# A change to a kernel

A Trainium2 kernel in raw Bass. Each change is traced through the code before it is run; then its result is given, and at the end why.

## The inputs

From the reference program:

~~~python
D_MODEL = 1024
BATCH = 1
SEQ = 256
DEPTH = 2
HEAD_DIM = 64
N_HEADS = D_MODEL // HEAD_DIM
D_FF = 4 * D_MODEL
DECAY_LORA = 64
AAA_LORA = 64
GATE_LORA = 160
N_SHIFT_MIX = 6
BLOCK_Q = 128
N_A_LAYERS = DEPTH // 2
N_B_LAYERS = DEPTH - N_A_LAYERS
NORM_EPS = 1e-6
GN_EPS = 64e-5
N_MIXERS = 2
NEG = -1e30
D_FF_2 = 4 * D_MODEL
RET_HEADS = 4
RET_DK = D_MODEL // RET_HEADS
RET_DV = 2 * RET_DK
RET_CHUNK = 128
RET_THETA = 10000.0
RET_IN = 2 * RET_HEADS * RET_DK + 2 * RET_HEADS * RET_DV
MOBA_HEADS = 8
MOBA_DH = D_MODEL // MOBA_HEADS
MOBA_BLOCK = 256
MOBA_TOPK = 3
MOBA_QCHUNK = 8
ROPE_THETA = 500000.0
ROPE_DIM = MOBA_DH // 4
MOBA_IN = 3 * MOBA_HEADS * MOBA_DH
_drawn_inputs = setup_inputs
def setup_inputs(seed=0):
    out = dict(first_inputs(seed))
    for name, value in second_inputs(seed + 1).items():
        if name != "x":
            out[name + "_2"] = value
    return out
def setup_inputs(seed=0):
    import zlib
    import numpy as np
    out = dict(_drawn_inputs(seed))
    spreads = {}
    factors = {'rwkv_w1': 8.0,
     'rwkv_w2': 8.0,
     'rwkv_a0': 2.977,
     'rwkv_a1': 3.052,
     'rwkv_a2': 3.171,
     'rwkv_k_k': 4.025,
     'rwkv_lnx_w': 2.787,
     'rwkv_lnx_b': 5.155,
     'kv_norm_g': 2.99,
     'k_norm_g': 5.84,
     'attn_norm_g': 5.918,
     'q_norm_g': 6.089,
     'ln_mlp_post_1_2': 2.787,
     'ln_mix_post_1_2': 2.904}
    for name, (base, spread) in spreads.items():
        noise = np.random.default_rng([zlib.crc32(name.encode()), seed]).standard_normal(out[name].shape)
        drawn = base * np.exp(spread * noise) if base else spread * noise
        out[name] = __import__('jax').numpy.asarray(drawn.astype(out[name].dtype))
    for name, factor in factors.items():
        out[name] = (out[name] * factor).astype(out[name].dtype)
    return out
~~~

## The kernel

This version passes the check below. Parts that the changes do not touch are left out, as marked.

~~~python
from contextlib import ExitStack
import numpy as np
import concourse.bass as bass
from concourse import mybir
F32 = mybir.dt.float32
F32R = mybir.dt.float32r
ACT = mybir.ActivationFunctionType
ALU = mybir.AluOpType
AXX = mybir.AxisListType.X
P = 128
D = 1024
T = 256
# ... lines 13 to 15 left out
RAW_RING, SPLIT_RING = 4, 2
UK, UN = 4, 512
# ... lines 18 to 26 left out
GEMMS = [("k", 8, 2), ("v", 8, 2), ("r", 8, 2), ("rwo", 8, 2), ("mlp0", 0, 0),
         ("fk", 8, 2), ("fq", 8, 2), ("fv", 8, 2), ("fo", 8, 2), ("mlp1", 0, 0),
         ("rq", 8, 2), ("rk", 8, 2), ("rv", 8, 4), ("rg", 8, 4), ("reo", 16, 2), ("mlp2", 0, 0),
         ("mq", 8, 2), ("mk", 8, 2), ("mv", 8, 2), ("mo", 8, 2), ("mlp3", 0, 0)]
READER = {"r": "act", "k": "act", "v": "act", "rwo": "sum", "fk": "act", "fv": "act", "fq": "act",
          "fo": "sum", "rq": "dve", "rk": "dve", "rv": "act", "rg": "act", "reo": "sum",
# ... lines 33 to 35 left out
def plan():
    u0, chunk0, u, g = {}, {}, 0, 0
    readers = []
    for name, kt, nn in GEMMS:
        u0[name], chunk0[name] = u, g
        if kt == 0:
            u += MLP_UNITS
            continue
        readers += [READER[name]] * nn
        u += nn * kt // UK
# ... lines 46 to 51 left out
U0, CHUNK0, READ_COUNT, UNITS = plan()
VECS = ["rwkv_norm_g", "mu0", "mu1", "mu2", "mu3", "mu4", "mu5", "w0", "a0", "k_k", "k_a", "r_k",
# ... lines 54 to 56 left out
TURNS = [("rwkv", "rwkv_norm_g", 8, True, 0), ("rwo", None, 8, False, 0), ("mlp0", "mlp_norm_g0", 8, True, 0),
         ("kv", "kv_norm_g", 8, True, 0), ("attn", "attn_norm_g", 8, False, 1), ("fo", None, 8, False, 0),
# ... lines 59 to 75 left out
BY_K = ("rwo", "fo", "mo")
# ... lines 77 to 121 left out
def build(nc, a, out):
    with ExitStack() as ctx:
# ... lines 124 to 128 left out
        raw = sb("raw", [P, RAW_RING, UK, UN])
        whi = sb("whi", [P, SPLIT_RING, UK, UN], F32R)
        wlo = sb("wlo", [P, SPLIT_RING, UK, UN], F32R)
# ... lines 132 to 201 left out
        M2 = [at(14592, 4, 3, P), raw[:, 2].rearrange("p k n -> p (k n)")[:, UN:4 * UN].rearrange(
# ... lines 203 to 210 left out
        BONUS = raw[:, 2].rearrange("p k (a t) -> p (k a) t", a=2)
        YQS = [raw[:, 2, 0], raw[:, 2, 0]] + [at(10496, UN)] * 2
        LNROW = raw[:, 3].rearrange("p (i k) n -> p i (k n)", i=2)
# ... lines 214 to 235 left out
        raw_landed = [sem(f"raw_landed{i}") for i in range(RAW_RING)]
        hi_done, lo_done, unit_used = sem("hi_done"), sem("lo_done"), sem("unit_used")
# ... lines 238 to 294 left out
        def raw_full(u):
            return 16 * (u // RAW_RING + 1)
        @block.sync
        def _(sp):
            def load_unit(name, u, row):
                if u >= RAW_RING:
                    sp.wait_ge(lo_done, 2 * (u - RAW_RING + 1))
                sp.dma_start(raw[:, u % RAW_RING].rearrange("p k n -> p (k n)"), a["w_" + name][row])\
                    .then_inc(raw_landed[u % RAW_RING], 16)
# ... lines 304 to 325 left out
            for name, kt, nn in GEMMS:
                if kt:
                    for i in range(nn * kt // UK):
# ... lines 329 to 335 left out
                    continue
# ... lines 337 to 345 left out
        def _(act):
            done = [0]
            def hi_unit(u):
                act.wait_ge(raw_landed[u % RAW_RING], raw_full(u))
                for e in range(2):
                    ks = slice(e * UK // 2, (e + 1) * UK // 2)
                    if u >= SPLIT_RING:
                        act.wait_ge(unit_used, 2 * (u - SPLIT_RING) + e + 1)
                    high, full = whi[:, u % SPLIT_RING, ks], raw[:, u % RAW_RING, ks]
# ... lines 355 to 357 left out
                    act.activation(high, full, ACT.Copy).then_inc(hi_done, 1)
            def hi_upto(n):
                while done[0] < min(n, UNITS):
                    hi_unit(done[0])
                    done[0] += 1
# ... lines 363 to 388 left out
            def turn_hi(name, banks=None):
                i = TI[name]
                _, g, kt, _, half = TURNS[i]
                for b in banks or range(kt // 2):
# ... lines 393 to 396 left out
                    if g is None:
                        x = turn_slot(name, b)
                        act.activation(XH[:, x:x + 2], src, ACT.Copy).then_inc(turned_hi, 1)
                        continue
# ... lines 401 to 404 left out
            def read_chunk(name, n, put, ahead=False):
                g, kt = CHUNK0[name] + n, dict((q[0], q[1]) for q in GEMMS)[name]
                ue = U0[name] + (n + 1) * kt // UK
# ... lines 408 to 494 left out
            def head_exp(a0, h, L, E):
                act.wait_ge(maxed, a0 + h + 1)
                if h >= 2:
                    act.wait_ge(e_turned, a0 + h - 1)
# ... lines 499 to 504 left out
            def attention(a0, heads, L, E, PT, ring, name):
                for h in range(1, heads + 1):
                    if 2 <= h < heads:
                        head_exp(a0, h, L, E)
                    if h >= 1:
                        g = h - 1
                        act.wait_ge(e_turned, a0 + g + 1)
                        if g >= ring:
                            act.wait_ge(av_prod, a0 + g - ring + 1)
# ... lines 514 to 572 left out
            low_rank_out(1, aT, "a0")
# ... lines 574 to 725 left out
            hi_upto(U0["fo"] + 1)
# ... lines 727 to 729 left out
            attention(0, NH, fL, fE, fPT, 4, "fo")
            turn_hi("fo", (0, 1))
            hi_upto(U0["fo"] + 3)
            turn_hi("fo", (2, 3))
            hi_upto(U0["fo"] + 4 + 1)
            turn_hi("mlp1", (0, 1))
            hi_upto(U0["fo"] + 4 + 2)
# ... lines 737 to 821 left out
        def _(dve):
            done = [0]
# ... lines 824 to 828 left out
            def lo_unit(u):
                for e in range(2):
                    ks = slice(e * UK // 2, (e + 1) * UK // 2)
                    dve.wait_ge(hi_done, 2 * u + e + 1)
                    low, full = wlo[:, u % SPLIT_RING, ks], raw[:, u % RAW_RING, ks]
                    high = whi[:, u % SPLIT_RING, ks].bitcast(F32)
                    if rope_unit(u):
                        dve.tensor_tensor(rope_halves(low, 0), rope_apart(full, 0), rope_halves(high, 0), ALU.subtract)
                        low, full, high = rope_halves(low, 1), rope_apart(full, 1), rope_halves(high, 1)
                    dve.tensor_tensor(low, full, high, ALU.subtract).then_inc(lo_done, 1)
            def lo_upto(n):
                while done[0] < min(n, UNITS):
                    lo_unit(done[0])
                    done[0] += 1
            def stats(name):
# ... lines 844 to 854 left out
                elif name in ("mlp2", "mlp3"):
# ... lines 856 to 871 left out
            def turn_lo(name, banks=None):
                i = TI[name]
                _, g, kt, _, half = TURNS[i]
                for b in banks or range(kt // 2):
# ... lines 876 to 878 left out
                    if g is None:
                        dve.tensor_tensor(XL[:, k:k + 2], src, XH[:, k:k + 2].bitcast(F32), ALU.subtract)\
                            .then_inc(turned_lo, 1)
                        continue
                    for j in range(2):
                        ins = dve.scalar_tensor_tensor(XL[:, k + j], src[:, j], gain(g, 2 * b + j),
                                                       XH[:, k + j].bitcast(F32), ALU.mult, ALU.subtract)
# ... lines 886 to 897 left out
            def mlp(i, after):
# ... lines 899 to 906 left out
                def hidden_lo(t):
                    dve.wait_ge(h_hi, t0 + t + 1)
                    dve.tensor_tensor(XL[:, KT + t % 8], HID[:, t % 4], XH[:, KT + t % 8].bitcast(F32), ALU.subtract)\
                        .then_inc(h_lo, 1)
                lo_upto(b + 2)
                for j in range(MLP_STEPS):
# ... lines 913 to 919 left out
                    for f in range(UK):
# ... lines 921 to 938 left out
            def post_norm(i, ue, bank0, row):
                if i % 2 == 0:
                    dve.wait_ge(post_in, 16 * (i + 2))
                order = squares_order(i)
                def gained(n, m):
                    if n == 0 and i in (1, 2):
                        dve.wait_ge(unit_used, 2 * (ue - 1))
                    else:
                        dve.wait_ge(pss_done, 4 * i + order.index((n, m)) + 1)
                    dve.tensor_tensor(PTMP[:, n, m], psum[bank0 + 2 * n + m][:, :], POST[:, row, n * UN:(n + 1) * UN],
                                      ALU.mult).then_inc(ptmp_done, 1)
                lo_upto(ue)
                for m in range(MT):
                    gained(0, m)
                if i < 3:
                    lo_upto(ue + 1)
                for m in range(MT):
                    dve.wait_ge(pss_done, 4 * i + order.index((0, m)) + 1)
                    dve.scalar_tensor_tensor(post_ms[:, m:m + 1], post_ss[:, m, 0:1], 1.0 / D,
                                             norm_w[:, m:m + 1] if i % 2 else eps_col, ALU.mult, ALU.add)\
                        .then_inc(pms_done, 1)
                    gained(1, m)
                    dve.wait_ge(psd_done, 2 * i + m + 1)
                    step(dve.reciprocal(post_rstd[:, m:m + 1], post_sd[:, m:m + 1]))
                    dve.wait_ge(ptmp_done, 4 * i + 3 + m)
                    if m and i < 3:
                        for h, signal in enumerate((first_columns, residual)):
                            s = slice(h * T, (h + 1) * T)
                            dve.scalar_tensor_tensor(X[:, m, s], PTMP[:, 0, m, s], post_rstd[:, m:m + 1], X[:, m, s],
                                                     ALU.mult, ALU.add).then_inc(signal, 1)
                        x = X[:, m, UN:D]
                        dve.scalar_tensor_tensor(x, PTMP[:, 1, m], post_rstd[:, m:m + 1], x, ALU.mult, ALU.add)\
                            .then_inc(residual, 1)
                        continue
                    for n in range(2):
                        x = X[:, m, n * UN:(n + 1) * UN]
                        dve.scalar_tensor_tensor(x, PTMP[:, n, m], post_rstd[:, m:m + 1], x, ALU.mult, ALU.add)\
                            .then_inc(residual, 1)
            def head_means(i, scale, eps):
                r, bank = (rn, 2) if i == 0 else (frn, 4)
                dve.wait_ge(sums_ready, i + 1)
                dve.tensor_scalar(r, psum[bank][:, 0:T], scale, eps, ALU.mult, ALU.add).then_inc(sums_ms, 1)
            def head_inverses(i):
                r = rn if i == 0 else frn
                dve.wait_ge(sums_sd, i + 1)
                if i == 0:
                    step(dve.tensor_scalar(r, r, 1e-12, None, ALU.max))
                dve.reciprocal(r, r).then_inc(rn_ready, 1)
            def head_sums(i, scale, eps):
                head_means(i, scale, eps)
                head_inverses(i)
            def att_norm(a0, g, dh, O):
                per = 512 // (MT * dh)
                h0, h1 = g * per, (g + 1) * per
                dve.wait_ge(expd, a0 + h1)
                s = att_sum[:, h0:h1]
                step(dve.reciprocal(s, s))
                dve.wait_ge(av_prod, a0 + h1)
                src = psum[6 + g % 2][:, :].rearrange("p (h m d) -> p m h d", h=per, m=MT)
                for m in range(MT):
                    ins = dve.tensor_tensor(
                        O[:, m, h0 * dh:h1 * dh].rearrange("p (h d) -> p h d", h=per), src[:, m],
                        s[:, :, m:m + 1].broadcast_to((P, per, dh)), ALU.mult)
                ins.then_inc(att_out, 1)
# ... lines 1003 to 1010 stand in the diff
                            dve.wait_ge(expd, a0 + h - 1)
                        dve.scalar_tensor_tensor(L[:, h % 2], psum[h % 2][:, 0:384], scale, CAUSAL,
                                                 ALU.mult, ALU.add).then_inc(masked, 1)
                        dve.wait_ge(masked, a0 + h + 1)
                        for m in range(MT):
                            c0, c1 = (0, P) if m == 0 else (P, 3 * P)
                            ins = dve.tensor_reduce(att_nmax[:, h % 4, m:m + 1], L[:, h % 2, c0:c1], AXX, ALU.max,
                                                    negate=True)
                        ins.then_inc(maxed, 1)
                    g = h - 4
                    if 0 <= g < heads - 1 and g % per == per - 1:
# ... lines 1022 to 1027 stand in the diff
            dve.memset(gn_eps, GN_EPS).then_inc(eps_ready, 1)
            norm_first()
            def mix_tiles(order, mu, ks):
                for k in ks:
                    ins = dve.scalar_tensor_tensor(XM[order % 2][:, k], xxT[:, k], gain(f"mu{mu}", k), hT[:, k],
                                                   ALU.mult, ALU.add)
                return ins
            def mix(order, mu):
                mix_tiles(order, mu, range(KT)).then_inc(mixed, 1)
            def mix_to_lo(j, order, half):
                dve.wait_ge(mix_hi, j)
                s = slice(half * KT, (half + 1) * KT)
                dve.tensor_tensor(XL[:, s], XM[order % 2], XH[:, s].bitcast(F32), ALU.subtract).then_inc(mix_lo, 1)
            def first_to_lo(b):
                dve.wait_ge(first_hi, b + 1)
                s = slice(2 * b, 2 * b + 2)
                dve.tensor_tensor(XL[:, s], XM[0][:, s], XH[:, s].bitcast(F32), ALU.subtract).then_inc(first_lo, 1)
            for b in range(4):
                s = slice(2 * b, 2 * b + 2)
                dve.wait_ge(hT_ready, b + 1)
                dve.tensor_tensor(xxT[:, s, 1:T], hT[:, s, 0:T - 1], hT[:, s, 1:T], ALU.subtract)
                dve.tensor_scalar(xxT[:, s, 0:1], hT[:, s, 0:1], -1.0, None, ALU.mult).then_inc(differences, 1)
                dve.wait_ge(differences, b + 1)
                mix_tiles(0, 2, range(2 * b, 2 * b + 2)).then_inc(first_mixed, 1)
                if b == 0:
                    lo_upto(1)
                    first_to_lo(0)
                if b == 2:
                    first_to_lo(1)
                    lo_upto(2)
                    first_to_lo(2)
            first_to_lo(3)
            mix_tiles(1, 1, range(2))
            lo_upto(3)
            mix_tiles(1, 1, range(2, KT)).then_inc(mixed, 1)
            dve.wait_ge(first_lo, 4)
            lo_upto(4)
            mix(2, 3)
            dve.wait_ge(rate_weighted, 1)
            dve.tensor_tensor(XA, XA, hT, ALU.add).then_inc(mixed, 1)
            mix_to_lo(1, 2, 1)
            lo_upto(5)
            dve.wait_ge(mix_lo, 1)
            mix(4, 0)
            lo_upto(6)
            dve.wait_ge(lora1, 2)
            mix(5, 5)
            mix_to_lo(2, 4, 0)
            lo_upto(7)
            dve.wait_ge(acc_read["act"], READ_COUNT[CHUNK0["k"] + 1][1])
            dve.tensor_scalar(key_rest, vecs[:, VECS.index("k_a"), :], -1.0, 1.0, ALU.mult, ALU.add).then_inc(rest_ready, 1)
            for p in range(KT):
                ins = dve.tensor_scalar(KKR[:, p], kT[:, p], gain("k_k", p), None, ALU.mult)
            ins.then_inc(prepared, 1)
            dve.wait_ge(lora2, 4)
            head_means(0, 1.0, 0.0)
            lo_upto(8)
            dve.wait_ge(mix_lo, 2)
            dve.wait_ge(lw_ready, 1)
            dve.memset(Lx[:, :, 0:1], 0.0)
            step(dve.memset(ones, 1.0))
            lw16 = lwT.rearrange("p k (c t) -> p (k c) t", c=2)
            for q in range(2 * KT):
                ins = dve.tensor_tensor_scan(Lx[:, q, 1:LW], ones, lw16[:, q], 0.0, ALU.mult, ALU.add)
# ... lines 1092 to 1095 left out
            step(dve.tensor_tensor(state_scale, Lc[:, :, 0, P], mid2[:, :, 0], ALU.subtract))
            step(dve.tensor_tensor(state_scale, state_scale, mid2[:, :, 1], ALU.add))
            dve.tensor_tensor(Lx, Lx, mids.broadcast_to((P, 2 * KT, LW)), ALU.subtract).then_inc(centred, 1)
# ... lines 1099 to 1144 left out
            def level(c, i, work):
                rows = slice(0, P if i < 4 else HD)
                for q in range(2):
# ... lines 1148 to 1150 left out
                    dve.tensor_tensor(ti, ti, psum[INVERSE_BANK[q]][rows, :], ALU.subtract).then_inc(inv_doubled, 1)
                    if i == 4:
                        dve.wait_ge(step_prod, 2 * c + q + 1)
                        tt = flat(TT_[:, q])
                        dve.tensor_tensor(tt, tt, psum[STEP_BANK[q]][:, :], ALU.subtract).then_inc(last_doubled, 1)
# ... lines 1156 to 1181 left out
            def group_norm(r, part):
# ... lines 1183 to 1187 left out
                elif part == 1:
                    dve.scalar_tensor_tensor(y, gn_sum.unsqueeze(2).broadcast_to((P, 8, HD)), -1.0 / HD, y, ALU.mult,
                                             ALU.add).then_inc(y_centred, 1)
                elif part == 2:
                    dve.wait_ge(y_squared, r + 1)
                    dve.tensor_reduce(gn_var, YQS[r].rearrange("p (h d) -> p h d", h=8), AXX, ALU.add).then_inc(gn_ms, 1)
                elif part == 3:
# ... lines 1195 to 1197 left out
                elif part == 4:
# ... lines 1199 to 1204 left out
            def first_work(i):
# ... lines 1206 to 1209 left out
                for q in {2: (0,), 4: (1,)}.get(i, ()):
                    dve.wait_ge(rho_ready, q + 1)
                    dve.wait_ge(kappa_ready, 1)
                    dve.wait_ge(lo_done, 2 * (U0["rwo"]))
# ... lines 1214 to 1256 left out
            dve.tensor_tensor(WFL, wf.rearrange("p k n -> p (k n)"), WFH.bitcast(F32), ALU.subtract).then_inc(wf_lo, 1)
# ... lines 1258 to 1293 left out
            step(dve.scalar_tensor_tensor(fz[0:NH, :], fz[0:NH, :], 0.0, fl[0:NH, :], ALU.min, ALU.subtract))
# ... lines 1295 to 1302 left out
            attention(0, NH, 1.0 / 8, fL, fCAUSAL, HD, fO, "fo")
            residual_chunks("fo", "mlp1")
# ... lines 1305 to 1315 left out
            for i, (name, dst) in enumerate((("rq", rQ), ("rk", rK))):
                for n in range(2):
# ... lines 1318 to 1321 left out
                    for j in range(2):
# ... lines 1323 to 1328 left out
                        dve.tensor_tensor(dst[:, h, 0], rA[s][:, 0], rB[s][:, 1], ALU.subtract)
# ... lines 1330 to 1421 left out
        def _(pool):
# ... lines 1423 to 1434 left out
                            pool.wait_ge(half_prod, 10 * c + 2 * (i - 2) + q + 1)
                        pool.tensor_tensor(MBM[c][i % 2][:, q].rearrange("p f h s -> p (f h) s"),
                                           MB[:, q].rearrange("p f h s -> p (f h) s"),
                                           masks[:, 2 + i:3 + i].broadcast_to((P, KT, HD)), ALU.mult)\
                            .then_inc(level_masked, 1)
            def gate(r):
                c, cols, n = r // 2, slice((r % 2) * UN, (r % 2 + 1) * UN), 3 * r
                v, gt = V[:, c, cols], G[:, c, cols]
                w = W[:, cols] if c else v
                bs = bonus[:, c * NH + (r % 2) * 8:c * NH + (r % 2) * 8 + 8]
                if c == 0:
                    pool.wait_ge(y_prod, 2 * r + 2)
                    pool.wait_ge(state_prod, 2 * r + 2)
                if r:
                    pool.wait_ge(half_prod, 20)
                pool.tensor_tensor(w.rearrange("p (h d) -> p h d", h=8), v.rearrange("p (h d) -> p h d", h=8),
                                   bs.unsqueeze(2).broadcast_to((P, 8, HD)), ALU.mult).then_inc(pool_step, 1)
                pool.wait_ge(pool_step, n + 1)
                pool.tensor_tensor(w, w, LNROW[:, 1, cols], ALU.add).then_inc(pool_step, 1)
                pool.wait_ge(pool_step, n + 2)
                pool.tensor_tensor(w, w, gt, ALU.mult).then_inc(pool_step, 1)
                pool.wait_ge(pool_step, n + 3)
                pool.tensor_tensor(gt, gt, LNROW[:, 0, cols], ALU.mult).then_inc(gate_ready, 1)
            def zero_tail(c):
                pool.wait_ge(p1_prod, 2 * c + 2)
                pool.wait_ge(t22_ready, 2 * c + 2)
                pool.memset(TT_[LOW].rearrange("p q f h s -> p (q f h s)"), 0.0).then_inc(tail_zeroed, 1)
            pool.wait_ge(kappa_ready, 1)
            level_masks(0)
            pool.wait_ge(level_masked, 8)
            pool.wait_ge(rho_ready, 2)
            pool.memset(M2[0][HD:P, :, :, 0:HD].rearrange("p h b t -> p (h b) t"), 0.0).then_inc(cleared, 1)
            pool.wait_ge(lo_done, 2 * (U0["rwo"]))
            for i in range(2):
                pool.dma_start(LNROW[:, i], a[ROWS[i]].partition_broadcast(P)).then_inc(lnrow_in, 16)
            zero_tail(0)
            pool.wait_ge(bonus_sum, 1)
            pool.memset(M2[1][HD:P, :, :, 0:HD].rearrange("p h b t -> p (h b) t"), 0.0).then_inc(cleared, 1)
            pool.wait_ge(lnrow_in, 32)
            gate(0)
            level_masks(1)
            gate(1)
            pool.wait_ge(gate_ready, 2)
            zero_tail(1)
            pool.wait_ge(tail_zeroed, 2)
            gate(2)
            gate(3)
            pool.wait_ge(gate_ready, 4)
            pool.wait_ge(h_lo, 4 * MLP_STEPS)
            pool.dma_start(wf.rearrange("p k n -> p (k n)"), a["wf"]).then_inc(fox_in, 16)
            pool.dma_start(fbias[0:NH, :], a["f_bias"]).then_inc(fox_in, 16)
            pool.dma_start(fCAUSAL, a["causal"]).then_inc(fox_in, 16)
            pool.dma_start(SPREAD.rearrange("p k f -> p (k f)"), a["head_spread"]).then_inc(spread_in, 16)
            pool.memset(fKP, 0.0).then_inc(zeroed, 1)
            pool.wait_ge(zeroed, 1)
            pool.wait_ge(negc_ready, 1)
            for f in range(2):
                pool.dma_start(fKP[HD * (1 - f):HD * (1 - f) + 1, f:NH:2, :], negc[8 * f:8 * f + 8, :])\
                    .then_inc(bias_in, 16)
            for f in (1, 0):
                if f:
                    pool.wait_ge(sums_ready, 3)
                else:
# ... lines 1498 to 1503 stand in the diff
            for i in range(2):
                pool.dma_start(POST[:, i], a[ROWS[2 + i]].partition_broadcast(P)).then_inc(post_in, 16)
            pool.wait_ge(h_lo, 12 * MLP_STEPS)
            for n, dst in (("rope_cos", mCOS), ("rope_sin", mSIN), ("causal", mCAUSAL)):
                pool.dma_start(dst, a[n]).then_inc(moba_in, 16)
            pool.memset(at(2976, 2 * 2 * T)[0:ROPE_2.stop], 0.0).then_inc(rope_zeroed, 1)
            pool.wait_ge(residual, 24)
            for i in range(2):
                pool.dma_start(POST[:, i], a[ROWS[4 + i]].partition_broadcast(P)).then_inc(post_in, 16)
        @block.tensor
        def _(pe):
            def turn(name, src, banks=None):
                i = TI[name]
                kt = TURNS[i][2]
                for b in banks or range(kt // 2):
                    if name == "reo" and b in (2, 3):
                        pe.wait_ge(turned_lo, SPLIT0[i] + b - 1)
                    if name == "reo" and b in (6, 7):
                        pe.wait_ge(turned_lo, SPLIT0[i] + b - 3)
                    for j in range(2):
                        for m in range(MT):
                            k = 2 * b + j
                            ins = pe.transpose(psum[turn_bank(name, b)][:, j * T + m * P:j * T + (m + 1) * P],
                                               src[:, m, k * P:(k + 1) * P], ident[:, :])
                    ins.then_inc(turned, 1)
            def turn_first():
                for f in range(2):
                    pe.wait_ge(xn_ready, f + 1)
                    pe.wait_ge(xn_act, f + 1)
                    turn("rwkv", XN, (2 * f, 2 * f + 1))
            def feed(name, f):
                pe.wait_ge(residual, RESIDUALS[name] - 2 * (1 - f))
                turn(name, X, (2 * f, 2 * f + 1))
            def feed_by_rows(name):
                for m in range(MT):
                    if m == 0:
                        pe.wait_ge(residual, RESIDUALS[name] - 2)
                    for b in range(2):
                        if m and b == 0:
                            pe.wait_ge(first_columns, FEEDS.index(name) - 5)
                        if m and b:
                            pe.wait_ge(residual, RESIDUALS[name] - 1)
                        for j in range(2):
                            k = 2 * b + j
                            ins = pe.transpose(psum[turn_bank(name, b)][:, j * T + m * P:j * T + (m + 1) * P],
                                               X[:, m, k * P:(k + 1) * P], ident[:, :])
                        if m:
                            ins.then_inc(turned, 1)
                feed(name, 1)
            def spread_row(col, bank, c0, rows):
                for m in range(MT):
                    ins = pe.matmul(psum[bank][0:rows, c0 + m * P:c0 + (m + 1) * P],
                                    col[:, m:m + 1].broadcast_to((P, rows)), ident[:, :], start=(m == 0), stop=(m == 1))
                return ins
            def passes(out_, x, w, xs, ws, start, stop_=False):
                (xh, xl), (wh, wl) = x, w
                pe.matmul(out_, xh[xs], wh[ws], start=start, stop=False)
                pe.matmul(out_, xh[xs], wl[ws], start=False, stop=False)
                return pe.matmul(out_, xl[xs], wh[ws], start=False, stop=stop_)
            def pair_by_parts(parts, b, tiles):
                high, low = parts
                high(b)
                for o, wh, wl, x, first, _ in tiles:
# ... lines 1567 to 1575 left out
            def chunk(name, n, form, half=0, kts=KT, ready=None, by_rows=False, mids=(), parts=None):
# ... lines 1577 to 1580 left out
                for kg in range(kts // UK):
                    u = U0[name] + n * (kts // UK) + kg
                    for first_kt, work in mids:
                        if first_kt == kg * UK:
                            work()
                    s = u % SPLIT_RING
                    for k in range(UK):
                        kt = kg * UK + k
# ... lines 1589 to 1593 left out
                        if by_rows and kg == kts // UK - 1:
                            break
                        if parts:
                            if k % 2 == 0:
                                pe.wait_ge(lo_done, 2 * u + k // 2 + 1)
                                pair_by_parts(parts, kt // 2, [
                                    (psum[(g % 2) * 2 + f // 2][:, (f % 2) * T:(f % 2 + 1) * T],
                                     whi[:, s, k + e, f * P:(f + 1) * P], wlo[:, s, k + e, f * P:(f + 1) * P],
                                     kt + e, kt + e == 0 and f % 2 == 0, kt + e == kts - 1 and f % 2 == 1)
                                    for e in range(2) for f in range(UK)]).then_inc(unit_used, 1)
                            continue
                        if k % 2 == 0:
                            pe.wait_ge(lo_done, 2 * u + k // 2 + 1)
                        first, last = kt == 0, kt == kts - 1
                        x = (half * KT + kt) % (2 * KT)
                        if form == "token":
                            for m in range(MT):
                                ins = passes(psum[(g % 2) * 2 + m][:, :], (XH, XL), (whi, wlo),
                                             (slice(None), x, slice(m * P, (m + 1) * P)),
                                             (slice(None), s, k), first, last)
                        else:
                            for f in range(UK):
                                o = psum[(g % 2) * 2 + f // 2][:, (f % 2) * T:(f % 2 + 1) * T]
                                ins = passes(o, (whi, wlo), (XH, XL),
# ... lines 1618 to 1621 left out
                    if by_rows and kg == kts // UK - 1:
                        pe.wait_ge(lo_done, 2 * u + 2)
                        for m in range(MT):
                            for k in range(UK):
                                x = (half * KT + kg * UK + k) % (2 * KT)
                                ins = passes(psum[(g % 2) * 2 + m][:, :], (XH, XL), (whi, wlo),
                                             (slice(None), x, slice(m * P, (m + 1) * P)),
                                             (slice(None), s, k), False, k == UK - 1)
# ... lines 1630 to 1636 left out
            def mlp(i, after):
                b, name, t0 = U0[f"mlp{i}"], f"mlp{i}", 4 * MLP_STEPS * i
                def up(u, j, kg):
                    for k2 in range(0, UK, 2):
                        kt = kg * UK + k2
                        pe.wait_ge(lo_done, 2 * u + k2 // 2 + 1)
                        if j == 0 and kt == 0 and i >= 2:
                            pe.wait_ge(turned_hi, SPLIT0[TI[name]] + 1)
                            w = [(psum[up_bank(f)], whi[:, u % SPLIT_RING, e, f * P:(f + 1) * P],
                                  wlo[:, u % SPLIT_RING, e, f * P:(f + 1) * P], e) for e in range(2) for f in range(UK)]
# ... lines 1647 to 1658 left out
                            continue
                        if j == 0:
                            pe.wait_ge(turned_lo, SPLIT0[TI[name]] + kt // 2 + 1)
                        for f in range(UK):
# ... lines 1663 to 1669 left out
                            for e in range(2):
                                pe.matmul(bank[:, :], whi[:, u % SPLIT_RING, k2 + e, cols],
                                          XHL[:, kt + e].rearrange("p h t -> p (h t)"), start=(kt + e == 0), stop=False)
                            for e in range(2):
                                ins = pe.matmul(bank[:, 0:T], wlo[:, u % SPLIT_RING, k2 + e, cols], XH[:, kt + e],
                                                start=False, stop=(kt + e == KT - 1))
                            if f == UK - 1:
                                ins.then_inc(unit_used, 1)
                            elif kt + 2 == KT:
                                ins.then_inc(up_done, 1)
                def down(u, n, j):
# ... lines 1681 to 1684 left out
                    for q in range(UK * MT):
                        k, m = (q % UK, q // UK) if by_rows else (q // MT, q % MT)
                        if m == 0 and k % 2 == 0:
                            pe.wait_ge(lo_done, 2 * u + k // 2 + 1)
                        if end and n == 1 and after and q == UK:
                            feed(after, 0)
                        ins = passes(psum[2 + 2 * n + m][:, :], (XH, XL), (whi, wlo),
                                     (slice(None), KT + 4 * (j % 2) + k, slice(m * P, (m + 1) * P)),
                                     (slice(None), u % SPLIT_RING, k), j == 0 and k == 0, end and k == UK - 1)
                        if by_rows and q == UK - 1:
                            ins.then_inc(half_done, 1)
                        if not by_rows and m and k % 2:
                            ins.then_inc(unit_used, 1)
                    if by_rows:
                        ins.then_inc(unit_used, 2)
                for j in range(MLP_STEPS):
                    ua = b + (4 * j - 2 if j else 0)
                    up(ua, j, 0)
                    up(ua + 1, j, 1)
                    if j:
                        down(ua + 2, 0, j - 1)
                        down(ua + 3, 1, j - 1)
                for n in range(2):
                    down(b + MLP_UNITS - 2 + n, n, MLP_STEPS - 1)
            def head_sums(i, sq):
                pe.wait_ge(sq_ready, i + 1)
                for p in range(KT):
                    q, j = p // 4, p % 4
                    ins = pe.matmul(psum[4 if i else 2][32 * j:32 * j + 32, 0:T], keep["head_window"][:, 14 - 2 * q:46 - 2 * q],
                                    sq[:, p], start=(q == 0), stop=(q == 1 and i == 0))
                if i:
                    pe.wait_ge(rstd_done, NORM0[TI["kv"]] + 1)
                    for m in range(MT):
                        ins = pe.matmul(psum[4][:, m * P:(m + 1) * P], norm_w[:, m:m + 1].broadcast_to((P, P)),
                                        ident[:, :], start=False, stop=(m == 1))
                ins.then_inc(sums_ready, 1)
            def head_spread(i, r):
                pe.wait_ge(rn_ready, i + 1)
                pe.wait_ge(spread_in, 16 if i == 0 else 32)
                for p in range(KT):
                    q, j = p // 4, p % 4
                    rows = slice(32 * j, 32 * j + 32)
                    ins = pe.matmul(psum[4 + j][:, q * T:(q + 1) * T], (SPREAD if i else SPREAD0)[rows, p], r[rows],
                                    start=(q == 0), stop=(q == 1))
                    if q:
                        ins.then_inc(rn_spread, 1)
            def head_logits(a0, h, q_of, k_of):
                if h >= 2:
                    pe.wait_ge(masked, a0 + h - 1)
                for m in range(MT):
                    c0, n = (0, P) if m == 0 else (P, T)
                    ins = pe.matmul(psum[h % 2][:, c0:c0 + n], q_of(h)[:, m * P:(m + 1) * P], k_of(h)[:, 0:n],
                                    start=(m == 0), stop=(m == 1))
                ins.then_inc(logits, 1)
            def attention(a0, heads, dh, q_of, k_of, E, PT, V_, name, O):
                per = 512 // (MT * dh)
                def values(g):
                    pe.wait_ge(pt_ready, a0 + g + 1)
                    if g % per == 0 and g // per >= 2:
                        pe.wait_ge(att_out, a0 // 4 + g // per - 1)
                    o = psum[6 + (g // per) % 2][:, (g % per) * MT * dh:(g % per + 1) * MT * dh]
                    v = V_[:, :, g * dh:(g + 1) * dh]
                    pt = PT[:, g % (4 if dh < P else 2)]
                    for q, (m, ks, first) in enumerate(((0, 0, g % per == 0), (1, 0, False), (1, 1, False))):
                        for t in range(0, P, dh):
                            ins = pe.matmul(o[t:t + dh, m * dh:(m + 1) * dh], pt[:, q * P + t:q * P + t + dh],
                                            v[:, ks], start=first, stop=(q == 2 and g % per == per - 1))
                    ins.then_inc(av_prod, 1)
# ... lines 1753 to 1758 stand in the diff
                            pe.wait_ge(acc_read["act"], READ_COUNT[CHUNK0["mv" if a0 else "fv"] + 1][1])
                        pe.wait_ge(expd, a0 + g + 1)
                        if g >= 2:
                            pe.wait_ge(pt_ready, a0 + g - 1)
                        for s in range(3):
                            ins = pe.transpose(psum[probabilities_bank(g)][:, s * P:(s + 1) * P], E[:, g % 2, s * P:(s + 1) * P],
                                               ident[:, :])
                        ins.then_inc(e_turned, 1)
                    if h == heads + 1:
# ... lines 1768 to 1773 stand in the diff
                        values(g - 1)
                        values(g)
            def att_last(a0, name, O):
                def ahead():
                    pe.wait_ge(att_out, a0 // 4 + 3)
                    turn(name, O, (2,))
                    pe.wait_ge(att_out, a0 // 4 + 4)
                    turn(name, O, (3,))
                return ahead
            pe.wait_ge(ident_in, 16)
            turn_first()
            def decay_and_rate():
                for k in range(KT):
                    for q, (w, x) in enumerate(((w1s, XM[1]), (a1s, XA))):
                        ins = pe.matmul(psum[4][q * LORA:(q + 1) * LORA, 0:T], w[:, k], x[:, k], start=(k == 0),
                                        stop=(k == KT - 1))
                        if k == KT - 1:
                            ins.then_inc(lora1, 1)
            def gate_in():
                for k in range(KT):
                    pe.matmul(psum[0][:, 0:T], g1s[:, k, 0:P], XM[1][:, k], start=(k == 0), stop=(k == KT - 1))
                for k in range(KT):
                    for q in range(4):
                        ins = pe.matmul(psum[1][q * QUARTER:(q + 1) * QUARTER, 0:HD], g1s[:, k, P:GATE],
                                        XM[1][:, k, q * HD:(q + 1) * HD], start=(k == 0), stop=(k == KT - 1))
                ins.then_inc(lora1, 1)
            chunk("k", 0, "feature", 0, parts=(lambda b: pe.wait_ge(first_hi, b + 1), lambda b: pe.wait_ge(first_lo, b + 1)))
            pe.wait_ge(lora_in, 16 * 16)
            chunk("k", 1, "feature", 0)
            pe.wait_ge(mixed, 3)
            decay_and_rate()
            chunk("v", 0, "token", 1, ready=lambda b: pe.wait_ge(mix_lo, 1))
            def low_rank(q, w2, t1):
                for half in range(2):
                    if q == 0:
                        pe.wait_ge(lora1_act, 2)
                    else:
                        pe.wait_ge(lora2_read, 2 * half + 2)
                    for j in range(2):
                        for e in range(2):
                            b = 2 * half + e
                            p, rows = 2 * b + j, slice(e * LORA, (e + 1) * LORA)
                            ins = pe.matmul(psum[4 + b][:, j * T:(j + 1) * T], w2[rows, p * P:(p + 1) * P], t1[rows, :],
                                            start=(j == 0), stop=(j == 1))
                            if j:
                                ins.then_inc(lora2, 1)
            low_rank(0, w2s, tw)
            pe.wait_ge(mixed, 5)
            pe.wait_ge(acc_read["act"], READ_COUNT[CHUNK0["v"]][1])
            gate_in()
            pe.wait_ge(const_in, 16 * (len(CONST_KEEP) - 2))
            head_sums(0, KKSQ)
            low_rank(1, a2s, ta)
            pe.wait_ge(sums_ms, 1)
            chunk("v", 1, "token", 1)
            def key_spread():
                pe.wait_ge(lora2_read, 8)
                head_spread(0, rn)
            def gates():
                pe.wait_ge(spread_read, 4)
                for b in range(4):
                    m, n = b // 2, b % 2
                    pe.matmul(psum[4 + b][:, :], sga[:, m * P:(m + 1) * P], g2a[:, n * UN:(n + 1) * UN], start=True,
# ... lines 1837 to 1872 left out
            def r_tiles():
                g = CHUNK0["r"] + 1
                pe.wait_ge(acc_read["act"], READ_COUNT[g - 2][1])
                for kt in range(KT):
                    u, k = U0["r"] + 2 + kt // UK, kt % UK
                    pe.wait_ge(lo_done, 2 * u + k // 2 + 1)
                    for f in range(UK):
                        o = psum[2 + f // 2][:, (f % 2) * T:(f % 2 + 1) * T]
                        ins = passes(o, (whi, wlo), (XH, XL),
                                     (slice(None), u % SPLIT_RING, k, slice(f * P, (f + 1) * P)), (slice(None), kt),
# ... lines 1883 to 1979 left out
            for c in range(2):
                for i in range(5):
# ... lines 1982 to 1984 left out
                    elif c and i == 0:
# ... lines 1986 to 2010 left out
                for g in range(4):
# ... lines 2012 to 2031 left out
                    elif c == 0:
# ... lines 2033 to 2083 left out
            def both_columns(name, ready, ahead, after=None):
                for kg in range(2):
                    for n in range(2):
# ... lines 2087 to 2090 left out
                        if kg == 0 and n == 0:
                            for b in range(2):
                                pe.wait_ge(lo_done, 2 * u + b + 1)
                                pe.wait_ge(turned_hi, SPLIT0[TI[name]] + b + 1)
                                for k in (2 * b, 2 * b + 1):
                                    for m in range(MT):
                                        o, x = psum[(g % 2) * 2 + m][:, :], XH[:, k, m * P:(m + 1) * P]
                                        pe.matmul(o, x, whi[:, u % SPLIT_RING, k], start=(k == 0), stop=False)
                                        pe.matmul(o, x, wlo[:, u % SPLIT_RING, k], start=False, stop=False)
                                pe.wait_ge(turned_lo, SPLIT0[TI[name]] + b + 1)
                                for k in (2 * b, 2 * b + 1):
                                    for m in range(MT):
                                        ins = pe.matmul(psum[(g % 2) * 2 + m][:, :], XL[:, k, m * P:(m + 1) * P],
                                                        whi[:, u % SPLIT_RING, k], start=False, stop=False)
                                ins.then_inc(unit_used, 1)
                            continue
                        for q in range(UK * MT):
                            k, m = (q % UK, q // UK) if by_rows else (q // MT, q % MT)
                            kt = kg * UK + k
                            if m == 0 and k % 2 == 0:
                                pe.wait_ge(lo_done, 2 * u + k // 2 + 1)
# ... lines 2112 to 2117 left out
                            ins = passes(psum[(g % 2) * 2 + m][:, :], (XH, XL), (whi, wlo),
                                         (slice(None), kt, slice(m * P, (m + 1) * P)), (slice(None), u % SPLIT_RING, k),
                                         kt == 0, kt == KT - 1)
                            if by_rows and q == UK - 1:
# ... lines 2122 to 2133 left out
            chunk("fq", 0, "feature", 1, ready=lambda b: pe.wait_ge(turned_lo, SPLIT0[TI["fo"]]),
# ... lines 2135 to 2162 left out
            attention(0, NH, HD, fox_query, fox_key, fE, fPT, fV, "fo", fO)
            both_columns("fo", split_ready("fo"), att_last(0, "fo", fO), "mlp1")
# ... lines 2165 to 2245 left out
def pack(w):
    k, n = w.shape
    return w.reshape(k // 512, UK, P, n // UN, UN).transpose(3, 0, 2, 1, 4).reshape(-1, P, UK * UN)
# ... lines 2249 to 2257 left out
def laid_out(i):
    f = {k: np.asarray(v) for k, v in i.items()}
    o = {"x": f["x"].reshape(MT, P, D).transpose(1, 0, 2)}
    per = {"rwkv_norm_g": f["rwkv_norm_g"][0], "w0": f["rwkv_w0"][0], "a0": f["rwkv_a0"][0],
# ... lines 2262 to 2278 left out
    w = {"r": f["rwkv_w_rkv"][0, 0], "k": f["rwkv_w_rkv"][0, 1], "v": f["rwkv_w_rkv"][0, 2],
         "rwo": f["rwkv_w_o"][0], "fk": f["kv_w"][:, :D], "fv": f["kv_w"][:, D:2 * D],
         "fq": f["attn_w_q"][0], "fo": f["attn_w_o"][0],
# ... lines 2282 to 2300 left out
~~~

## The check

Each version is built for the chip and then run in the instruction-level simulator with its race detector on. The run must end, and the outputs must be finite and agree with the reference within bounds. A version can fail by a data race, a semaphore race, a deadlock, NaN or inf, wrong values, a read of memory that it has not written, or a refusal by the build. The simulator fills memory that was never written with NaN and refuses most reads of bytes that still belong to an earlier tile.

## Change 1, to the kernel above

~~~diff
--- before.py
+++ after.py
@@ -1003,8 +1003,10 @@
             def attention(a0, heads, scale, L, CAUSAL, dh, O, name):
                 per = 512 // (MT * dh)
                 for h in range(heads + 4):
-                    if h == 2:
+                    if h == 2 and a0:
                         lo_upto(U0[name] + 1)
+                    elif h == 2:
+                        done[0] = U0[name] + 1
                     if h < heads:
                         dve.wait_ge(logits, a0 + h + 1)
                         if h >= 2:
@@ -1022,6 +1024,8 @@
                         att_norm(a0, g // per, dh, O)
                 turn_lo(name, (0, 1))
                 att_norm(a0, 3, dh, O)
+                if a0 == 0:
+                    dve.wait_ge(lo_done, 2 * (U0[name] + 1))
                 lo_upto(U0[name] + 3)
                 turn_lo(name, (2, 3))
             dve.memset(eps_col, NORM_EPS).then_inc(eps_ready, 1)
@@ -1498,6 +1502,13 @@
                     pool.wait_ge(odd_read, 4)
                 pool.dma_start(fQ2[f][HD * (1 - f):HD * (1 - f) + 1].rearrange("p k t -> p (k t)"), a["ones_row"])\
                     .then_inc(bias_in, 16)
+            u = U0["fo"]
+            pool.wait_ge(lo_done, 2 * u)
+            for e in range(2):
+                ks = slice(e * UK // 2, (e + 1) * UK // 2)
+                pool.wait_ge(hi_done, 2 * u + e + 1)
+                pool.tensor_tensor(wlo[:, u % SPLIT_RING, ks], raw[:, u % RAW_RING, ks],
+                                   whi[:, u % SPLIT_RING, ks].bitcast(F32), ALU.subtract).then_inc(lo_done, 1)
             pool.wait_ge(h_lo, 8 * MLP_STEPS)
             for n, dst in (("ret_decay", at(0, RET_H * T)), ("ret_cos", rCOS), ("ret_sin", rSIN)):
                 pool.dma_start(dst, a[n]).then_inc(ret_in, 16)
@@ -1753,6 +1764,11 @@
                 for h in range(heads + 3):
                     if 2 <= h + 1 < heads:
                         head_logits(a0, h + 1, q_of, k_of)
+                    if h == heads and dh == P:
+                        values(h - 3)
+                    elif h == heads:
+                        values(h - 4)
+                        values(h - 3)
                     g = h - 1
                     if 0 <= g < heads:
                         if g == 2:
@@ -1768,6 +1784,8 @@
                         pe.wait_ge(att_out, a0 // 4 + 2)
                         turn(name, O, (0, 1))
                     g = h - 3
+                    if h == heads:
+                        continue
                     if g >= 0 and dh == P:
                         values(g)
                     elif g >= 0 and g % 2:
~~~

### Trace

1. The hunks in order.
   - DVE `attention`: at `h == 2` with `a0 == 0`, `lo_upto(U0[name] + 1)` becomes the build-time assignment `done[0] = U0[name] + 1`. The call with nonzero `a0` keeps its split.
   - DVE, after the last `att_norm`: a new `dve.wait_ge(lo_done, 2 * (U0[name] + 1))` for `a0 == 0`.
   - Pool: after the `ones_row` DMAs, two subtracts write `wlo` of unit `U0["fo"]` and increment `lo_done`.
   - PE `attention`, at `h == heads`: `values` moves ahead of the transposes. It touches banks 6 and 7, `pt_ready`, `att_out` and `av_prod`.
   - PE, at the loop's end: `if h == heads: continue` skips the old place.

2. DVE assignment. Call u = U0["fo"]. Formerly `lo_unit(u)` waited `hi_done` at 2u+1 and 2u+2, and raised `lo_done` to 2u+1 and 2u+2. Now `done[0]` becomes u+1, so the next `lo_upto(U0[name] + 3)` emits units u+1 and u+2. Could units below u be skipped? That needs `done[0]` < u at entry. The lines just before the call (1296 to 1302, and those in the gap before) are left out. PE's program puts the fv work before its `attention`, and ACT's `hi_upto(U0["fo"] + 1)` is before its own. Nothing printed shows `done[0]` other than u there; this remains an unseen dependency.

3. Does Pool do the same work? The replaced DVE code is `tensor_tensor(low, full, high, ALU.subtract)` over `wlo[:, u % SPLIT_RING, ks]`, with ks = 0:2 then 2:4. Pool's operands are the same slices and bitcast: [128, 2, 512], all in SBUF, none in PSUM. The Trainium skill's GPSIMD page allows an elementwise op there and forbids PSUM only. The output keeps the F32R dtype of `wlo`, and the inputs are fp32. fo is not among the rope projections, so the halves form should not apply; the body of `rope_unit` is left out.

4. Who has written the inputs? `hi_done` 2u+e+1 follows ACT's activation of half e, which itself waited `raw_landed[u % RAW_RING]`. So Pool's wait covers both the raw data and `whi`. Is the `wlo` slot free? ACT waited `unit_used` at 2(u−2)+e+1 before that activation, so PE had finished the same half of unit u−2. The wait carries to Pool through `hi_done`.

5. Later overwrites. The load into this raw slot is unit u+4: `sp.wait_ge(lo_done, 2 * (u - RAW_RING + 1))` gives 2(u+1), which includes both Pool increments. ACT's unit u+2 overwrites this `whi` slot after `unit_used` reaches 2u+1 and 2u+2. PE gives those after `pe.wait_ge(lo_done, 2 * u + b + 1)`, hence after Pool's half. DVE's `wlo` write for u+2 follows ACT's `hi_done`. All closed.

6. Is `lo_done` now a semaphore with racing increments? Its values go: DVE up to 2u, Pool 2u+1 and 2u+2, DVE from 2u+3. Pool's first act is `pool.wait_ge(lo_done, 2 * u)`, so its increments follow all DVE ones below. DVE waits 2(u+1) before its first increment for u+1. Pool's two halves use the same partitions on every core, and each instruction increments at completion of all eight cores. The wait 2u+1 can be met only by the first half unless the second could complete first; the GPSIMD page gives each core strict order, so the first half completes no later. Other calls that split on DVE between these points: the printed DVE `attention` body has none. No two producers can meet one threshold in different ways.

7. Could Pool arrive too late or in a cycle? Its nearest earlier waits in the queue are `sums_ready` 3 and `odd_read` 4, from the fox query preparation, then `lo_done` 2u and `hi_done` 2u+2. ACT emits `hi_upto(U0["fo"] + 1)` before its `attention`, and that needs `unit_used` only up to 2(u−1), an fv unit. The next Pool wait, `h_lo` 8·MLP_STEPS, belongs to mlp1 and comes after. DVE's new wait sits after `turn_lo(name, (0, 1))` and `att_norm(a0, 3, ...)`, neither of which Pool needs. PE's fo work comes after `attention`. No cycle closes.

8. PE, heads = 16, dh = 64. Formerly at h = 16, g = 13 is odd: `values(12)`, `values(13)` after the transpose of head 15. Now `values(h - 4)`, `values(h - 3)` are again 12 and 13, issued before it. At h = 17, g = 14 is even: nothing. At h = 18: 14 and 15. At h = 14 and 15 the count is unchanged (10 and 11 at 14). Each head occurs once and `av_prod` keeps its order. `continue` stands after the `heads + 1` block and before the last statements of the loop, so it drops only the old calls.

9. Can the moved `values` wait on something PE issues later? `values(13)` waits `pt_ready` 14. ACT produces it at its h = 14, after `e_turned` 14, which PE raised at h = 14. ACT's ring wait there is `av_prod` 13−4+1 = 10, from `values(9)` at h = 12. The `head_exp(14)` ahead of it needs `maxed` 15, from logits 15 at PE's h = 13. `values(12)` waits `att_out` 2, from DVE's `att_norm` 1 at h = 11, needing `av_prod` 8 (h = 10). All are issued earlier; the transpose of 15 raises `e_turned` 16, which none of these needs.

10. PE, heads = 8, dh = 128. At h = 8, `values(5)` moves ahead of head 7's transpose. It waits `pt_ready` 16+6, whose source is the transpose of head 5 at h = 6; the ring of 2 needs `av_prod` for head 3, done at h = 6. g = 5 is odd with per = 2, so there is no `att_out` wait. At h = 9 and 10 come 6 and 7. Each once.

11. PSUM. Heads 12 to 15 accumulate in bank 7, started by head 12 alone. Transposes now fall between 13 and 14, as they already fall between 9 and 10 of the previous group. `probabilities_bank` is left out; its banks keep the `pt_ready` wait before reuse, and the value bank keeps its `att_out` wait. The earlier issue adds no second reader.

12. Weighing. The riskiest new access is Pool's write of the fo unit's `wlo`, closed by `hi_done` before and `lo_done` 2(u+1) after. The assignment to `done[0]` rests on the unseen entry count, an open point; if it were lower the run would hang at Pool's 2u wait. On the printed lines, the forecast is a pass.

Verdict before the run: it passes the check (chance of passing: 77 in 100).

### Result

The version passed the check. It also gave the right result on a Trainium2 chip.

## Why change 1 passed

A near version failed with a semaphore race:

~~~text
SemaphoreRace: DVE (I-4238) increments semaphore 105:lo_done from 122 to 123 and is not ordered after SP (I-205)'s wait for it >= 122, which can be met by Pool (I-5978) (incremented it to 121), Pool (I-5980) (incremented it to 122) and also by Pool (I-5978) (incremented it to 121) and this update: on hardware the wait may pass after either.
~~~

From that version to this one:

~~~diff
--- before.py
+++ after.py
@@ -1025,4 +1025,6 @@
                 turn_lo(name, (0, 1))
                 att_norm(a0, 3, dh, O)
+                if a0 == 0:
+                    dve.wait_ge(lo_done, 2 * (U0[name] + 1))
                 lo_upto(U0[name] + 3)
                 turn_lo(name, (2, 3))
~~~

The easiest break is `lo_done`, which now counts increments from two engines. `U0["fo"]` is 60, so Pool raises it 120 to 122 and DVE then continues with unit 61. Pool waits for `2 * u` first, so DVE's earlier increments are ordered before it. DVE executes `dve.wait_ge(lo_done, 2 * (U0[name] + 1))`, that is 122, before `lo_upto(U0[name] + 3)`, so its first increment can only be 122 to 123.

The near version lacks just that wait. DVE's subtract for unit 61 needed only its own `hi_done`, so its increment could stand in for Pool's second one. The message shows it: SP's wait for 122 could be met by I-5978 and I-5980, or by I-5978 and DVE's update. By `2 * (u - RAW_RING + 1)`, 122 is the wait for loading unit 64 into unit 60's raw slot, likely while Pool still reads its second half. The rule is that an increment which a wait did not count, and which could stand in for one that it counted, must be ordered after that wait or after the increments it counted.

Moving `values` changes only order: heads 12 and 13 still precede 14 and 15, and the waits they meet depend on work issued earlier.

The trace in hindsight. Step 6 decided it: Pool's entry wait of 2u and DVE's new wait of 2(u+1) put the three runs of increments in order, with u = 60 giving 120 and 122. Step 5 had already found the SP load of unit u+4 that depends on 2(u+1), the wait named in the near message, though step 12 credits `hi_done` and `lo_done` without naming the new DVE wait. Recounting heads 12 to 15, `pt_ready` 14, `av_prod` 10 and `att_out` 2 agrees with the code. Step 2 rested on left-out lines for DVE's entry count, step 3 on the body of `rope_unit`, step 11 on `probabilities_bank`; the pass settles these for the simulator, and the reported chip run gave the right result.

To carry over. When one unit of a counted stream moves to another engine, check that the new engine waits for the old count and that the old engine's own next increment is ordered after the new increments, as by a wait for them, or after the waits that count them, even where it does not read the moved data.
